# A change to a kernel

A Trainium2 kernel in raw Bass. Each change is traced through the code before it is run; then its result is given, and at the end why.

## The inputs

From the reference program:

~~~python
D_MODEL = 1024
BATCH = 1
SEQ = 1024
DEPTH = 2
DEC_BATCH = 8
DEC_SEQ = 4
PAST_LEN = 512
PAGE_SIZE = 128
HEAD_DIM = 128
N_MIXERS = 2
DIL_GROUPS = ((128, 1), (512, 4), (2048, 16))
N_GROUPS = len(DIL_GROUPS)
HEADS_PER_GROUP = 4
N_HEADS_A = N_GROUPS * HEADS_PER_GROUP
WIDTH_A_QKV = N_HEADS_A * HEAD_DIM
WIDTH_A_OUT = HEADS_PER_GROUP * HEAD_DIM
N_MEM = 256
MEM_HEADS = 4
WIDTH_MEM = MEM_HEADS * HEAD_DIM
N_HEADS_B = 8
WIDTH_B = N_HEADS_B * HEAD_DIM
CONV_W = 4
CHUNK = 64
BRANCH_A = WIDTH_A_OUT + WIDTH_MEM
BRANCH_B = WIDTH_B + WIDTH_MEM
IN_A = 3 * WIDTH_A_QKV + WIDTH_MEM + BRANCH_A
IN_B = 3 * WIDTH_B + 2 * N_HEADS_B + WIDTH_MEM + BRANCH_B
N_LAYERS_A = (DEPTH + 1) // 2
N_LAYERS_B = DEPTH // 2
N_BUCKETS = 32
MAX_EXACT = N_BUCKETS // 2
MAX_DIST = 2048
EPS = 1e-6
NEG = -1e30
SCALE = HEAD_DIM ** -0.5
kernel_name = 'dilated_swa_gated_delta_hybrid_step'
_drawn_inputs = setup_inputs
def setup_inputs(seed: int = 0) -> dict:
    key = jax.random.key(seed)
    ks = iter(jax.random.split(key, 32))
    def nrm(shape, scale):
        return jax.random.normal(next(ks), shape, jnp.float32) * scale
    def win(g):
        return (N_LAYERS_A, DEC_BATCH, min(DIL_GROUPS[g][0], PAST_LEN), HEADS_PER_GROUP, HEAD_DIM)
    mem_shape = (DEPTH, DEC_BATCH, N_MEM, MEM_HEADS, HEAD_DIM)
    dt = jnp.exp(jax.random.uniform(next(ks), (N_LAYERS_B, N_HEADS_B), jnp.float32,
                                    math.log(1e-3), math.log(1e-1)))
    return {
        'x_prompt': nrm((BATCH, SEQ, D_MODEL), 1.0),
        'x_sample': nrm((DEC_BATCH, DEC_SEQ, D_MODEL), 1.0),
        'cache_win_k0': nrm(win(0), 1.0),
        'cache_win_v0': nrm(win(0), 1.0),
        'cache_win_k1': nrm(win(1), 1.0),
        'cache_win_v1': nrm(win(1), 1.0),
        'cache_win_k2': nrm(win(2), 1.0),
        'cache_win_v2': nrm(win(2), 1.0),
        'state_conv': nrm((N_LAYERS_B, DEC_BATCH, CONV_W - 1, 3 * WIDTH_B), 1.0),
        'state_delta': nrm((N_LAYERS_B, DEC_BATCH, N_HEADS_B, HEAD_DIM, HEAD_DIM), 0.1),
        'cache_mem_k': nrm(mem_shape, 1.0),
        'cache_mem_v': nrm(mem_shape, 1.0),
        'mem_prompt': nrm((BATCH, N_MEM, D_MODEL), 1.0),
        'norm_w': 1.0 + nrm((DEPTH, D_MODEL), 0.02),
        'final_norm_w': 1.0 + nrm((D_MODEL,), 0.02),
        'rel_bias': nrm((N_BUCKETS, N_HEADS_A), 0.5),
        'w_in_a': nrm((N_LAYERS_A, D_MODEL, IN_A), D_MODEL ** -0.5),
        'w_out_a': nrm((N_LAYERS_A, BRANCH_A, D_MODEL), BRANCH_A ** -0.5),
        'w_in_b': nrm((N_LAYERS_B, D_MODEL, IN_B), D_MODEL ** -0.5),
        'conv_w': nrm((N_LAYERS_B, CONV_W, 3 * WIDTH_B), CONV_W ** -0.5),
        'a_log': jnp.log(jax.random.uniform(next(ks), (N_LAYERS_B, N_HEADS_B), jnp.float32, 1.0, 16.0)),
        'dt_bias': jnp.log(jnp.expm1(dt)),
        'o_norm_w': 1.0 + nrm((N_LAYERS_B, HEAD_DIM), 0.02),
        'w_out_b': nrm((N_LAYERS_B, BRANCH_B, D_MODEL), BRANCH_B ** -0.5),
        'w_mem_kv': nrm((DEPTH, D_MODEL, 2 * WIDTH_MEM), D_MODEL ** -0.5),
    }
def setup_inputs(seed=0):
    import zlib
    import numpy as np
    out = dict(_drawn_inputs(seed))
    spreads = {}
    factors = {}
    for name, (base, spread) in spreads.items():
        noise = np.random.default_rng([zlib.crc32(name.encode()), seed]).standard_normal(out[name].shape)
        drawn = base * np.exp(spread * noise) if base else spread * noise
        out[name] = jnp.asarray(drawn.astype(out[name].dtype))
    for name, factor in factors.items():
        out[name] = (out[name] * factor).astype(out[name].dtype)
    return out
~~~

## The kernel

This version passes the check below. Parts that the changes do not touch are left out, as marked.

~~~python
import itertools
import math
from contextlib import ExitStack
import numpy as np
import concourse.bass as bass
from concourse import mybir
from concourse.alu_op_type import AluOpType as ALU
F32 = mybir.dt.float32
ACT = mybir.ActivationFunctionType
AX = mybir.AxisListType.X
P = 128
D = 1024
# ... lines 13 to 17 left out
TOK = SEQ + NS
# ... lines 19 to 23 left out
HB = 8
# ... lines 25 to 32 left out
PART = TOK // 3
# ... lines 34 to 88 left out
(M_ID, M_CUM, M_ONE, M_GE, M_GT, M_LEV, M_BLOCK) = (0, 1, 2, 3, 4, 5, 7)
# ... lines 90 to 94 left out
class Chain:
    def __init__(self, nc, eng, name):
        self.eng, self.sem, self.n = eng, nc.alloc_semaphore(name), 0
# ... lines 98 to 114 left out
def build(nc, ins, outs):
# ... lines 116 to 128 left out
    sb = nc.alloc_sbuf_tensor("arena", [P, size], F32)
# ... lines 130 to 141 left out
    mat = lambda m: mats[:, m, :]
# ... lines 143 to 145 left out
    brT = take(12, TOK)
# ... lines 147 to 297 left out
    def tables_copied(pool):
        pool.wait_ge(tab_out, 32)
        pool.dma_start(toep, toep_rows.unsqueeze(1).to_broadcast([3 * H, P, 3 * P])).then_inc(tab_copied, 16)
    def sample_tables_in(pool):
        nc.gpsimd.memset(b2[:, :, :], NEG).then_inc(b2_set, 1)
        for h in range(H):
            pool.dma_start(bias_s[h * NS:(h + 1) * NS].rearrange("p g c -> p (g c)"),
                           sampb[h].unsqueeze(0).to_broadcast([NB, DT, 6 * P])).then_inc(tab_in, 16)
# ... lines 306 to 317 left out
    def _(sp):
# ... lines 319 to 326 left out
        sp.dma_start(wb, norm_w[0].unsqueeze(0).to_broadcast([P, D])).then_inc(w_in, 16)
# ... lines 328 to 432 left out
    def _(dve):
        own = Chain(nc, dve, "in_dve")
# ... lines 435 to 447 left out
        def token_sums(half):
# ... lines 449 to 451 left out
            nc.vector.tensor_tensor(tok_d[:, :, lo:hi], hT[:, KH:KD, HALF + lo:HALF + hi],
                                    hT[:, 0:KH, HALF + lo:HALF + hi], ALU.subtract).then_inc(tok_sums, 1)
# ... lines 454 to 551 left out
    upper = brT[:, 8:12, :].rearrange("p a b -> p (a b)")
    Z_wide = upper[:, 0:NS * P].rearrange("p (n c) -> p n c", c=P)
    Z = [[Z_small[0], Z_wide, Z_small[1]], [Z_mem[:, 0:NB, :], Z_mem[:, NB:2 * NB, :]]]
    def spread(a, g):
# ... lines 556 to 570 left out
    m1_ev, m1_tr, m1_tev = (sem(f"mem1_{n}") for n in ("read", "turned", "turned_read"))
# ... lines 572 to 582 left out
    PER_TASK = NPROD * KH
    NTASK = 2 * NPAIR
    FIRST_TASKS = 4
    TURNS = (6, 6, 8, 0)
    needs = lambda s: {0: 12 * (s // 4) + 4, 1: 12 * (s // 4) + 6, 2: 12 * (s // 4) + 10, 3: 12 * (s // 4) + 12}[s % 4]
    def segments():
        out, at_ = {}, FIRST_TASKS * PER_TASK
        for s in range(NSTAGE):
# ... lines 591 to 593 left out
            for n in range(TURNS[g]):
                out[(s, "turn", n)] = at_, at_ + int(n >= 2 and at_ < end)
                at_ = out[(s, "turn", n)][1]
            first, over = at_, 8 if more else 7
            for u in range(8):
                out[(s, "u", u)] = at_, first + (end - first) * min(u + 1, over) // over
                at_ = out[(s, "u", u)][1]
            out[(s, "tail", 0)] = at_, at_ + ((6 if g == 3 else 10) if more else 0)
            at_ = out[(s, "tail", 0)][1]
            for n in range(4 if g == 3 else 0):
                out[(s, "last", n)] = at_, at_ + int(more)
                at_ = out[(s, "last", n)][1]
# ... lines 606 to 609 left out
        lo, hi = SEG[seg]
# ... lines 611 to 690 left out
    def _(pe):
# ... lines 692 to 776 left out
        def turn_probs(s, u):
# ... lines 778 to 783 left out
            cs = (0, 1) if wide(g, u) else (1,)
            turn(e, [(c, pr[:, x % 2, c * P:(c + 1) * P]) for c in cs])
        def values(s, u):
            g, x, h = s % 4, unit(s, u), s // 4
            e = EBASE[g] + 56 * h + ENT[g] - (8 if g < 3 else 12) + u
            cs = (0, 1) if wide(g, u) else (1,)
# ... lines 790 to 872 left out
    def _(act):
# ... lines 874 to 909 left out
        def exps(s, u):
            g, x = s % 4, unit(s, u)
            c = 0 if wide(g, u) else P
            act.wait_ge(mx_done, x + 1)
            if g == 3:
                nm, l = stat[:, u:u + 1], stat[:, 8 + u:9 + u]
                after(act, p_norm, 8 * (s // 4) + u - 7)
            else:
                o = ow if g else og[0]
                nm, l = o[:, u, E:E + 1], o[:, u, E + 1:E + 2]
            nc.scalar.activation(pr[:, x % 2, c:256], sS[:, x % 2, c:256], ACT.Exp, bias=nm,
                                 accum_out=l).then_inc(p_done, 1)
        for t, i in ALL_FIRST:
            evacuate(t, i)
        for s in range(NSTAGE):
# ... lines 925 to 927 left out
            for u in range(8):
# ... lines 929 to 935 left out
                if s % 4 == 3 and u == 4:
                    act.wait_ge(comb_w, s // 4 * 2 + 1)
                    nc.scalar.activation(wcomb[:, 1, :], wcomb[:, 0, :], ACT.Exp).then_inc(comb_e, 1)
# ... lines 939 to 951 left out
    def _(dve):
        own = Chain(nc, dve, "dve_a")
# ... lines 954 to 986 left out
        def turned(e, dst, w=256, lo=0):
            dve.wait_ge(t_done, e + 1)
            nc.vector.tensor_copy(dst, tB[e % 2][:, lo:lo + w]).then_inc(t_read, 1)
# ... lines 990 to 1108 left out
    def _(pool):
        own = Chain(nc, pool, "pool_a")
# ... lines 1111 to 1130 left out
        def token_rest(half):
# ... lines 1132 to 1134 left out
            nc.gpsimd.tensor_tensor(v, v, hT[:, 0:KH, lo:hi], ALU.subtract).then_inc(tok_rest, 1)
            four = lambda y: y.rearrange("p (a b) c -> p a b c", b=2)
            nc.gpsimd.tensor_tensor(tok_f[:, :, :, lo:hi], four(hT[:, KH:KD, lo:hi]), four(tok_e[:, :, lo:hi]),
                                    ALU.subtract).then_inc(tok_rest, 1)
        def beside(t, i):
            pair, n = t // 2, SUBS[t % 2][1] - SUBS[t % 2][0]
            if i == 4:
                pool.wait_ge(pr_dve, 4 * t + 2)
                pool.wait_ge(pr_act, 4 * t + 3)
                nc.gpsimd.tensor_tensor(w1s1[:, 0:n], w1s1[:, 0:n], u3[:, 0:n], ALU.subtract).then_inc(pr_pool, 1)
# ... lines 1145 to 1196 left out
    vn = [new_4[:, 2, :], new_4[:, 3, :], new_2[:, 1, :]]
# ... lines 1198 to 1217 left out
    (zz, qz, ktd, nsd, nev, std, ssr, smx, sexp, sn, ptv, vd, oc, ob) = (
        sem(f"wa_{n}") for n in ("zeroed", "queries_spread", "turned", "new_scores", "new_read", "scores", "scores_read",
# ... lines 1220 to 1241 left out
    def _(sp):
# ... lines 1243 to 1264 left out
        sp.dma_start(ad[:, 0, :], a_log.to_broadcast([P, HB])).then_inc(gate_in, 16)
        sp.dma_start(ad[:, 1, :], dt_bias.to_broadcast([P, HB])).then_inc(gate_in, 16)
# ... lines 1267 to 1271 left out
    def _(pool):
# ... lines 1273 to 1280 left out
        nc.gpsimd.tensor_copy(spread(0, 1), gathered(0, 1, q_of[0](1))).then_inc(qz, 1)
        pool.wait_ge(t_read, EBASE[4] * H)
        pool.wait_ge(o_read, 8 * NSTAGE)
        pool.dma_start(wb, norm_w[1].unsqueeze(0).to_broadcast([P, D])).then_inc(w_in, 16)
# ... lines 1285 to 1288 left out
        for g in range(2):
            nc.gpsimd.tensor_copy(spread(1, g), gathered(1, g, q_of[1](g))).then_inc(qz, 1)
# ... lines 1291 to 1501 left out
    def _(dve):
        own = Chain(nc, dve, "wa_dve")
# ... lines 1504 to 1550 left out
        def probs_spread(a):
            for part_ in range(2 - a):
# ... lines 1553 to 1556 left out
                for k in range(n):
                    src = b[:, k * P:(k + 1) * P]
                    x = 4 * part_ + k
                    if a:
                        nc.vector.tensor_copy(spread(1, x), gathered(1, x, src)).then_inc(ptv, 1)
# ... lines 1562 to 1565 left out
                    else:
                        nc.vector.tensor_copy(spread(0, x // 2), gathered(0, x // 2, src)).then_inc(ptv, 1)
# ... lines 1568 to 1635 left out
    AT, MT = (take(NT, P) for _ in range(2))
    LT = take(4, P)
    small_at = at[0]
    take(4, P)
    MTd, Md = (sb[:, small_at + o:small_at + o + P].rearrange("p (c e) -> p c e", e=32) for o in (0, P + 16))
    X = {k: upper[:, P * (k - 1):P * k].rearrange("p (c e) -> p c e", e=32) for k in range(FIRST_LEVEL, LEVELS - 1)}
    NBASE = 32 // BASE
    picked = upper[:, 0:4 * (BASE - 1) * NBASE].rearrange("p (c j b) -> p c j b", c=4, b=NBASE)
    below = upper[:, P:2 * P].rearrange("p (a x) -> p a x", x=BASE)
    qsq, ksq = (upper[:, 640 + 512 * i:1152 + 512 * i].rearrange("p (c e) -> p c e", e=P) for i in range(2))
# ... lines 1646 to 1654 stand in the diff
    t1, r_sb, vn = take(2, P), take(2, P), take(2, P)
    S = take(2, P)
    S_of = lambda h, c: S3[(NT * h + c) % 3]
    cst = take(24, NB * (CW - 1))
    cwT = take(CW, 24)
    NG = 66
    beta, lbeta, g_, gc, gl, eg, egl, ekd = (take(NG) for _ in range(8))
    eglu = take(64)
    hd = take(2, 8, NT)
    MQ, ZM = (rbase + 16100, rbase + TOK), (rbase + 16100 + TOK, rbase + 3 * TOK)
    assert at[0] <= MQ[0]
    S3 = [S[:, 0, :], S[:, 1, :], sb[:, ZM[0] + TOK:ZM[0] + TOK + P]]
    mq_of = lambda s: sb[:, MQ[s % 2]:MQ[s % 2] + TOK]
    zm_of = lambda s: sb[:, ZM[s % 2]:ZM[s % 2] + TOK]
    ZO = ((rbase, rbase + 2 * TOK), (rbase + 6 * TOK, rbase + 7 * TOK))
    zo_of = lambda s, i: sb[:, ZO[s % 2][i]:ZO[s % 2][i] + TOK]
    kdec = mkT[:, 0:H, :].rearrange("p a b -> p (a b)").rearrange("p (c e) -> p c e", e=P)
    vb = mv[:, 0:2, :].rearrange("p a b -> p (a b)").rearrange("p (c e) -> p c e", e=P)
    flat = lambda v: v.rearrange("p a b -> p (a b)")
    nconv = sb[:, qs_at:qs_at + 24 * 27].rearrange("p (b r) -> p b r", r=27)
    sd = flat(bias_s).rearrange("p (i t) -> p i t", i=3)
    gate_cols_of = ((0, 384), (384, 768), (768, TOK))
    temps = sb[:, AT_at:AT_at + 3 * 1024]
# ... lines 1678 to 1682 left out
        "parts", "parts_read", "mm", "read", "act", "sums", "conv_turned", "conv_in"))
    GR = ((0, 4), (4, 8))
    NPB = 9
    NWB = 5
    NG_ = 2 * HB
# ... lines 1688 to 1703 stand in the diff
    def p_names(G, s):
        names = [(G + (n in NEXT), n) for n in PREP.get(s, ())]
        if s in level_in:
            names.append((G, level_name(*level_in[s])))
        return [(g, n) for g, n in names if g < NG_]
    def r_names(g, s):
        cl, x = RSLOT[s]
# ... lines 1711 to 1717 stand in the diff
                work += p_names(G, s)
            if s == AT_SS and G + 1 < NG_:
                work.append((G + 1, "ss"))
            if s == AT_OT and G > 1:
                work.append((G - 2, "ot"))
            if G and s in RSLOT:
                work += [(G - 1, n) for n in r_names(G - 1, s)]
    work.append((NG_ - 1, "ot"))
    place, count, read_at = {}, {"act": 0, "dve": 0}, []
    for n, (g, name) in enumerate(work):
# ... lines 1728 to 1731 left out
    (pd, pr_, wk, rd_act, rd_dve, cvd, sild, sqd, hdv, hda, exd, mt0, onm, sqo, fac, tails, sqrt_o, cstep, xzero,
     cvs, spread, base, tap, chosen) = (
        sem(f"b_{n}") for n in (
            "piece_done", "piece_read", "work_done", "work_read_act", "work_read_dve", "convolved", "silu_done",
            "squares_done", "head_dve", "head_act", "exps", "inverse_begun", "outputs_normed", "out_squares",
# ... lines 1737 to 1739 left out
    reads = {"act": rd_act, "dve": rd_dve}
    def left(eng, g, name):
        n = place[(g, name)]
        eng.wait_ge(wk, n + 1)
        return bank[3 + n % NWB]
    def readout(eng, g, name):
        who, v = read_at[place[(g, name)]]
# ... lines 1747 to 1753 stand in the diff
        return slice(32 * i, 32 * i + 32)
    def both(k):
        w, t = 1 << k, P + 16 - (1 << k)
        v = sb[:, small_at + w:small_at + w + 2 * t].rearrange("p (t x) -> p t x", t=2)[:, :, 0:P]
        return v.rearrange("p t (r two w) -> p t r two w", two=2, w=w)[:, :, :, 0, :]
# ... lines 1759 to 1772 left out
    assert starts[-1] == len(units)
    def units_at(G, s, half=None):
        lo = starts[G] + sum(a + b for a, b in slots[G][:s])
        mid, hi = lo + slots[G][s][0], lo + sum(slots[G][s])
# ... lines 1777 to 1784 stand in the diff
    @block.sync
    def _(sp):
        def state_away(h):
            readout(sp, 2 * h + 1, f"su{NT - 1}")
# ... lines 1789 to 1803 left out
    def _(pe):
# ... lines 1805 to 1839 left out
        def gate_sums():
# ... lines 1841 to 1845 left out
            nc.tensor.matmul(bank[6][:, 66:130], mat(M_ONE), unit_g, start=True, stop=True).then_inc(gm2, 1)
# ... lines 1847 to 1852 left out
        def to(g, name, mms):
            o = bank_free(g, name)
            for c, (l, r) in enumerate(mms):
                if r is None:
                    m = nc.tensor.transpose(o[:, c * P:(c + 1) * P], l, ident)
                else:
                    m = nc.tensor.matmul(o[:, c * P:(c + 1) * P], l, r, start=True, stop=True)
            m.then_inc(wk, 1)
# ... lines 1861 to 1872 left out
        def outputs(g):
            pe.wait_ge(onm, g + 1)
            to(g, "ot", [(o_sb[:, c, :], None) for c in range(*GR[g % 2])])
        def norms(g):
            pe.wait_ge(sqd, 2 * (g + 1))
            o = bank_free(g, "ss")
# ... lines 1879 to 1884 left out
        def chunk_step(g, s):
            (q, k_, v) = (qkvT[:, g // 2 % 2, i, :] for i in range(3))
            ch = lambda t: t[:, c * P:(c + 1) * P]
            cl, x = RSLOT[s]
            c = GR[g % 2][0] + cl
            if x == "a" and c:
                readout(pe, g if cl else g - 1, f"su{c - 1}")
                to(g, f"ks{c}", [(ch(k_), S_of(g // 2, c))])
                to(g, f"qs{c}", [(ch(q), S_of(g // 2, c))])
            elif x == "b":
                readout(pe, g, f"zt{LEVELS - 1}")
                readout(pe, g, f"ks{c}" if c else "vt")
# ... lines 1897 to 1912 stand in the diff
                to(G, "kk", [(ch(k_, c), ch(k_, c)) for c in cs])
            elif name == "qk":
                to(G, "qk", [(ch(k_, c), ch(q, c)) for c in cs])
            elif name == "kt":
                to(G, "kt", [(ch(k_, c), None) for c in cs])
            elif name == "vt":
                to(G, "vt", [(ch(v, c), None) for c in cs])
        def matrix_step(G, s):
            cs, lt = range(*GR[G % 2]), LTs[G % 2]
            for g, name in p_names(G, s):
                if name in PREP.get(s, ()):
                    turned(g, name)
            if s in level_in:
                k, x = level_in[s]
                over = [(n, i, quarter(i), quarter(i ^ 1)) for n in range(4) for i in range(4)]
                if x == "x":
                    if k == FIRST_LEVEL:
                        pe.wait_ge(mt0, G + 1)
                    else:
                        readout(pe, G, f"zz{k - 1}")
                    if k < LEVELS - 2:
                        to_blocks(G, f"x{k}", [(i, 16 * n, lt[q, n, q], side(Md[q, n, :], k, 0))
                                               for n, i, q, _ in over])
                    elif k < LEVELS - 1:
                        to_blocks(G, f"x{k}", [(i, 32 * n, lt[o, n, q], Md[o, n, :]) for n, i, q, o in over])
                    else:
                        to_tiles(G, f"x{k}", [((P // 2, P), lt[0:P // 2, n, P // 2:P], M_half[0:P // 2, n, :])
                                              for n in range(4)])
                else:
                    readout(pe, G, f"x{k}")
# ... lines 1943 to 1950 left out
                    else:
                        to_tiles(G, f"zt{k}", [((0, P // 2), X_last[P // 2:P, n, :], MT[P // 2:P, c, P // 2:P])
                                               for n, c in enumerate(cs)])
# ... lines 1954 to 1960 left out
        gate_sums()
        for u in units[(NEARLY + 3) * KD:NORM_AT]:
            unit(*u)
        pe.wait_ge(gev, 3)
# ... lines 1965 to 1974 stand in the diff
            for s in SLOTS:
                if G < NG_:
                    matrix_step(G, s)
                if s == AT_SS and G + 1 < NG_:
                    norms(G + 1)
                if s == AT_OT and G > 1:
# ... lines 1981 to 1989 left out
    def _(act):
# ... lines 1991 to 2033 left out
        def first_tap(g, i):
            h, gr = g // 2, g % 2
            act.wait_ge(pr_, NPB * h + (2 * i + 2 if gr == 0 else 7 + i))
            nc.scalar.activation(qkvT[:, h % 2, i, gr * 512:(gr + 1) * 512], xpad[:, i, gr * 512:gr * 512 + 512],
# ... lines 2038 to 2044 stand in the diff
            act.wait_ge(hdv, 3 * g + 1)
            nc.scalar.activation(w[:, LK, :], w[:, RK, :], ACT.Ln).then_inc(hda, 1)
        def out_roots(g):
# ... lines 2048 to 2057 stand in the diff
            readout(act, G, "kk")
            if G:
                act.wait_ge(base, NBS * (G - 1) + 1)
            for i in range(4):
                q = quarter(i)
                nc.scalar.copy(picked[q].rearrange("p c j b -> p c b j"),
                               LTs[G % 2][q, :, q].rearrange("p c (b j) -> p c b j", j=BASE)[:, :, :, 1:]).then_inc(chosen, 1)
        def chunk_step(g, s):
            h, w = g // 2, hd[:, g // 2 % 2]
            cl, x = RSLOT[s]
            c = GR[g % 2][0] + cl
            if x == "a" and c:
                b = left(act, g, f"qs{c}")
                nc.scalar.activation(t1[:, c % 2, :], b[:, 0:P], ACT.Copy, scale=eg[:, col(c, h)]).then_inc(rd_act, 1)
            elif x == "b":
                b = left(act, g, f"tr{c}")
                nc.scalar.copy(vn[:, c % 2, :], b[:, 0:P]).then_inc(rd_act, 1)
            elif x == "c":
                if not cl:
                    act.wait_ge(hdv, 3 * g + 3)
                readout(act, g, f"av{c}")
                nc.scalar.activation(junk_s, o_sb[:, c, :], ACT.Square, scale=w[:, RQ, c:c + 1],
                                     accum_out=w[:, SO, c:c + 1]).then_inc(sqo, 1)
# ... lines 2081 to 2083 left out
        nc.scalar.activation(ad[:, 0, :], ad[:, 0, :], ACT.Exp)
# ... lines 2085 to 2088 left out
        nc.scalar.activation(gt[2], gt[1], ACT.Exp, scale=-1.0).then_inc(ge, 1)
# ... lines 2090 to 2094 left out
        nc.scalar.activation(beta, lbeta, ACT.Exp)
        nc.scalar.activation(eg, gc, ACT.Exp)
        nc.scalar.activation(egl, gl, ACT.Exp)
        nc.scalar.activation(eglu, eglu, ACT.Exp)
        nc.scalar.activation(ekd, ekd, ACT.Exp).then_inc(ge, 1)
# ... lines 2100 to 2102 left out
            piece(0, j)
        act.wait_ge(ge, 3)
        norm_roots(0)
        norm_logs(0)
        silu(0, 2)
# ... lines 2108 to 2114 stand in the diff
        silu(1, 2)
        piece(*third)
        for G in range(NG_ + 1):
            for s in SLOTS:
                if G < NG_:
                    if s == AT_CHOICE and G + 1 < NG_:
                        choose_blocks(G + 1)
                if s == AT_ROOTS:
                    if G > 1:
                        out_roots(G - 2)
                    if G + 1 < NG_:
# ... lines 2126 to 2135 stand in the diff
                    piece(*u)
                if s == AT_LOGS and G + 1 < NG_:
                    norm_logs(G + 1)
                if 0 < G < NG_ - 1 and s == 0:
                    silu(G + 1, 2)
                if G + 2 < NG_ and s in silu_at:
                    silu(G + 2, silu_at[s])
                if G + 2 < NG_ and s in TAP_AT:
                    first_tap(G + 2, TAP_AT[s])
    @block.vector
    def _(dve):
        own = Chain(nc, dve, "b_dve")
# ... lines 2148 to 2165 left out
            else:
                stepped[0] += 1
                x.then_inc(cstep, 1)
        wide4 = lambda v: v.unsqueeze(1).to_broadcast([P, 4, P])
        bk = lambda b: b[:, :].rearrange("p (c i) -> p c i", i=P)
# ... lines 2171 to 2196 stand in the diff
            dve.wait_ge(sqrt_o, g + 1)
            own(nc.vector.reciprocal(w[:, SO, :], w[:, SO, :]))
            nc.vector.tensor_tensor(w[:, SO, :], w[:, SO, :], w[:, RQ, :], ALU.mult).then_inc(fac, 1)
        def outputs(g):
            b = left(dve, g, "ot")
            nc.vector.tensor_scalar(brT[:, g // 2, g % 2 * 512:(g % 2 + 1) * 512], b[:, :], onw, None,
# ... lines 2203 to 2226 stand in the diff
            for g, name in p_names(G, s):
                if name in PREP.get(s, ()):
                    turned(g, name)
            if s in level_in:
                k, x = level_in[s]
                hi = P // 2
                b = left(dve, G, level_name(k, x))
                if x == "x" and k < LEVELS - 2:
# ... lines 2235 to 2237 left out
                    nc.vector.tensor_tensor(sides(X[k], k, 0),
                                            b[:, 0:64].rearrange("p (c r w) -> p c r w", c=4, w=1 << k),
                                            m.unsqueeze(1).to_broadcast([P, 4] + list(m.shape[1:])),
                                            ALU.mult).then_inc(rd_dve, 1)
                elif x == "x" and k < LEVELS - 1:
                    nc.vector.tensor_copy(flat(X[k]), b[:, 0:P]).then_inc(rd_dve, 1)
                elif x == "x":
                    nc.vector.tensor_copy(X_last[hi:P, :, :],
                                          b[hi:P, 0:256].rearrange("p (c w) -> p c w", c=4)).then_inc(rd_dve, 1)
                elif k < LEVELS - 2:
                    nc.vector.tensor_tensor(both(k), both(k),
                                            b[:, 0:P].rearrange("p (t r w) -> p t r w", t=2, w=1 << k),
                                            ALU.subtract).then_inc(rd_dve, 1)
                elif k < LEVELS - 1:
                    dve.wait_ge(spread, G + 1)
                    for i, v in ((1, M_half[quarter(1), :, quarter(0)]), (2, MT[quarter(2), cs, quarter(3)]),
                                 (0, MT[quarter(0), cs, quarter(1)])):
                        z = nc.vector.tensor_scalar(v, b[quarter(i), 0:P].rearrange("p (c e) -> p c e", c=4),
                                                    -1.0, None, ALU.mult)
                    z.then_inc(rd_dve, 1)
                else:
                    nc.vector.tensor_scalar(MT[0:hi, cs, hi:P], b[0:hi, 0:256].rearrange("p (c w) -> p c w", c=4),
# ... lines 2260 to 2265 stand in the diff
                                .to_broadcast([P, 4 * (BASE - 1), NBASE, BASE])).then_inc(base, 1)
        def base_step(G, n):
            j = BASE - 1 - n
            done = NBS * G + 1 + 2 * n
            rows_ = spread_rows.rearrange("p (c j b e) -> p c j b e", c=4, b=NBASE, e=BASE)[:, :, j - 1, :, 0:j]
# ... lines 2271 to 2273 left out
            nc.vector.tensor_tensor(t, rows_, m[:, :, :, j:j + 1].to_broadcast([P, 4, NBASE, j]), ALU.mult).then_inc(base, 1)
            dve.wait_ge(base, done + 1)
            nc.vector.tensor_tensor(m[:, :, :, 0:j], m[:, :, :, 0:j], t, ALU.subtract).then_inc(base, 1)
# ... lines 2277 to 2279 left out
        def chunk_step(g, s):
            h, w = g // 2, hd[:, g // 2 % 2]
            cl, x = RSLOT[s]
            c = GR[g % 2][0] + cl
# ... lines 2284 to 2290 stand in the diff
                if c:
                    readout(dve, g, f"qs{c}")
                    nc.vector.tensor_tensor(o_sb[:, c, :], b[:, 0:P], t1[:, c % 2, :], ALU.add).then_inc(rd_dve, 1)
                else:
                    nc.vector.tensor_copy(o_sb[:, c, :], b[:, 0:P]).then_inc(rd_dve, 1)
                b = left(dve, g, f"su{c}")
                if c:
                    if c == 2 and h:
                        dve.wait_ge(s_out, 16 * h)
                    nc.vector.scalar_tensor_tensor(out=S_of(h, c + 1), in0=S_of(h, c),
                                                   scalar=egl[:, col(c, h)], in1=b[:, 0:P], op0=ALU.mult,
                                                   op1=ALU.add).then_inc(rd_dve, 1)
                else:
                    nc.vector.tensor_copy(S_of(h, 1), b[:, 0:P]).then_inc(rd_dve, 1)
        def gate_rows_read():
# ... lines 2306 to 2309 left out
            for p0 in (0, 2):
                dve.wait_ge(gpd, p0 + 1)
                after(dve, gpr, p0)
                if p0:
                    nc.vector.tensor_copy(gate_rows[2][:, 256:384].rearrange("p (r t) -> p r t", r=H),
                                          bank[7][:, 256:288].unsqueeze(1).to_broadcast([P, H, NS]))
                n = 384 - 64 * p0
                nc.vector.tensor_copy(gate_rows[p0][:, 0:n], bank[5 + p0][:, 0:n]).then_inc(gpr, 1)
        def gates():
# ... lines 2319 to 2331 left out
            own(nc.vector.tensor_tensor(gt[5][:, :, HB:2 * HB], gt[5][:, :, HB:2 * HB],
                                        ad[:, 0, :].unsqueeze(1).to_broadcast([P, 9, HB]), ALU.mult))
            own(nc.vector.tensor_scalar(gt[5][:, :, 0:HB], gt[5][:, :, 0:HB], -1.0, None, ALU.mult))
            for src, dst in ((0, lbeta), (HB, g_)):
                own(nc.vector.tensor_copy(dst[:, 0:64].rearrange("p (n h) -> p n h", h=HB),
                                          gt[5][:, 0:NT, src:src + HB]))
                own(nc.vector.tensor_tensor(sel[:, 0:2, :], gt[5][:, NT, src:src + HB].rearrange("p (a b) -> p a b", b=H),
                                            mats[:, M_HSEL, 0:H].unsqueeze(1).to_broadcast([P, 2, H]), ALU.mult))
# ... lines 2340 to 2344 left out
        def gate_sums_read():
            dve.wait_ge(gm2, 1)
            own(nc.vector.tensor_copy(gc, bank[5][:, 0:66]))
            own(nc.vector.tensor_copy(gl, bank[6][:, 0:66]))
            own(nc.vector.tensor_copy(eglu, bank[6][:, 66:130]))
            nc.vector.tensor_tensor(ekd, gl, gc, ALU.subtract).then_inc(gev, 1)
# ... lines 2351 to 2357 left out
                gate_sums_read()
        norm_inverses(0)
        for w in range(CW):
            conv(1, 0, w)
# ... lines 2362 to 2371 stand in the diff
        for n in range(EARLY_STEPS):
            base_step(0, n)
        for G in range(NG_ + 1):
            for s in SLOTS:
                if G < NG_:
                    matrix_step(G, s)
                if s == AT_OT and G > 1:
# ... lines 2379 to 2381 left out
                if s == AT_INV:
# ... lines 2383 to 2386 left out
                if s == AT_FACTORS and G + 1 < NG_:
                    factors(G + 1)
                if G < NG_ and s in STEPS:
                    first = EARLY_STEPS + sum(n for t, n in STEPS.items() if t < s)
                    for n in range(first, first + STEPS[s]):
                        base_step(G, n)
                    if first + STEPS[s] == BASE - 1:
                        base_turned(G)
                if G + 1 < NG_:
                    if s == AT_ROWS:
                        base_rows(G + 1)
                    elif s in STEPS_BEFORE:
                        first = sum(n for t, n in STEPS_BEFORE.items() if t < s)
                        for n in range(first, first + STEPS_BEFORE[s]):
                            base_step(G + 1, n)
                if G + 2 < NG_ and s in conv_at:
                    conv(G + 2, *conv_at[s])
# ... lines 2404 to 2406 left out
    def _(pool):
        own = Chain(nc, pool, "b_pool")
# ... lines 2409 to 2430 left out
        def squares(g, i):
            cs = slice(GR[g % 2][0] * P, GR[g % 2][1] * P)
# ... lines 2433 to 2437 left out
        def scale_outputs(g):
            cs = slice(*GR[g % 2])
# ... lines 2440 to 2443 left out
        def spread_diagonals(G):
# ... lines 2445 to 2449 left out
            x.then_inc(spread, 1)
# ... lines 2451 to 2463 left out
        for G in range(NG_ + 1):
# ... lines 2465 to 2574 left out
    def _(act):
        def piece(j):
# ... lines 2577 to 2583 left out
            cs = slice(part_ * PART, part_ * PART + n)
# ... lines 2585 to 2617 left out
    def _(dve):
        own = Chain(nc, dve, "m_dve")
# ... lines 2620 to 2629 left out
        def turned(s, u):
            x = 8 * s + u
            dve.wait_ge(tn2, x + 1)
            nc.vector.tensor_copy(pT2[:, x % 2, :], bank[5 + x % 2][:, 0:256]).then_inc(tr2, 1)
# ... lines 2634 to 2699 left out
    LTs, ATs, Ms, Xs, rs, vns, os_, t1s, KSr = (take(2, P) for _ in range(9))
# ... lines 2701 to 2732 left out
    (zz, zd, qz, qd, ktd, std, ssr, smx, sexp, sn, ptv, vd, oc, ob) = (
        sem(f"wb_{n}") for n in ("zeroed", "deltas_zeroed", "queries_spread", "deltas_spread", "turned", "scores", "scores_read", "max",
# ... lines 2735 to 2742 left out
    def spread(v):
# ... lines 2744 to 2810 left out
    def _(pool):
# ... lines 2812 to 2822 left out
        pool.dma_start(wb, final_w.unsqueeze(0).to_broadcast([P, D])).then_inc(w_in, 16)
# ... lines 2824 to 2828 left out
        for g in range(2):
            nc.gpsimd.tensor_copy(spread(Zm[g]), gathered(qms)).then_inc(qz, 1)
        pool.wait_ge(zd, 4)
        for i in range(2):
            for t in range(2):
                nc.gpsimd.tensor_copy(spread(Zd[i][t]), gathered(tl(sd[:, 1 - i, :], t))).then_inc(qd, 1)
# ... lines 2835 to 3043 left out
    def _(act):
        own = Chain(nc, act, "d_act_own")
# ... lines 3046 to 3052 left out
        for t in range(LAST):
# ... lines 3054 to 3077 left out
            elif s == SEXP:
                v = S_m.rearrange("p a b -> p (a b)")
                act.wait_ge(smx, 1)
                nc.scalar.activation(v, v, ACT.Exp, bias=sm_[:, 0:1], scale=1.0, accum_out=sm_[:, 1:2]).then_inc(sexp, 1)
# ... lines 3082 to 3111 left out
    def _(dve):
        own = Chain(nc, dve, "wb_dve")
# ... lines 3114 to 3153 left out
        for t in range(LAST):
# ... lines 3155 to 3159 left out
            if s == ("key", 0):
                dve.wait_ge(dac, 1)
                nc.vector.reciprocal(sw[:, :, 0:2], sw[:, :, 0:2]).then_inc(du, 1)
            elif s == ("key", 2):
# ... lines 3164 to 3167 left out
                nc.vector.tensor_tensor(sw[:, :, 6:7], sw[:, :, 6:7], gt2(lbeta), ALU.add).then_inc(ddv, 1)
# ... lines 3169 to 3173 left out
            elif s == ("key", 3):
                dve.wait_ge(dpe, 3)
                own(nc.vector.tensor_tensor(LTs[:, :, :], rows2(bank[B7], 0), wide2(M_SGT), ALU.add))
                nc.vector.tensor_tensor(ATs[:, :, :], rows2(bank[B7], 256), wide2(M_SGE), ALU.add).then_inc(du, 1)
# ... lines 3178 to 3181 left out
            elif s == ("key", 5):
# ... lines 3183 to 3186 left out
                nc.vector.tensor_tensor(MTs[:, :, :], wide2(M_ID), MTs[:, :, :], ALU.subtract).then_inc(ddv, 1)
# ... lines 3188 to 3190 left out
            elif s == ("z", 0):
                dve.wait_ge(dpe, 6)
                nc.vector.tensor_tensor(MTs[:, :, :], MTs[:, :, :], rows2(bank[B5], 0), ALU.subtract).then_inc(ddv, 1)
# ... lines 3194 to 3210 left out
            elif s == ("probs", 0):
                w = turns[s]
                dve.wait_ge(ktd, w + 1)
                for g in range(2):
                    nc.vector.tensor_copy(spread(Zm[g]), gathered(bank[BK0 + w % 2][:, g * P:(g + 1) * P])).then_inc(ptv, 1)
# ... lines 3216 to 3269 left out
        nc.vector.reciprocal(stat[:, 32 + NT:33 + NT], stat[:, 16 + NT:17 + NT]).then_inc(er, 1)
# ... lines 3271 to 3297 left out
~~~

## The check

Each version is built for the chip and then run in the instruction-level simulator with its race detector on. The run must end, and the outputs must be finite and agree with the reference within bounds. A version can fail by a data race, a semaphore race, a deadlock, NaN or inf, wrong values, a read of memory that it has not written, or a refusal by the build. The simulator fills memory that was never written with NaN and refuses most reads of bytes that still belong to an earlier tile.

## Change 1, to the kernel above

~~~diff
--- before.py
+++ after.py
@@ -1646,9 +1646,10 @@
     M_half = upper[:, 1664:1920].rearrange("p (c e) -> p c e", e=P // 2)
     X_last = upper[:, 1920:2176].rearrange("p (c e) -> p c e", e=P // 2)
     spread_rows = upper[:, 2176:2176 + 4 * (BASE - 1) * 32]
-    LTs = [LT, upper[:, 3072:3584].rearrange("p (c e) -> p c e", e=P)]
-    to_logs, to_roots = (v.rearrange("p (t n) -> p t n", t=2)
-                         for v in (upper[:, 3584:3584 + 128], sb[:, small_at + 384:small_at + 512]))
+    spare = brT[:, HB - 1, 0:1024].rearrange("p (i c e) -> p i c e", i=2, e=P)
+    LTs = [LT, spare[:, 0]]
+    ATs = [AT[:, 0:4, :], AT[:, 4:8, :], spare[:, 1]]
+    to_logs, to_decays, minus_eg = (sb[:, small_at + 304 + 64 * i:small_at + 368 + 64 * i] for i in range(3))
     junk_s, junk_p = take(P), take(1)
     conv_t = take(NS).rearrange("p (b t) -> p b t", t=DT)
     o_sb = take(NT, P)
@@ -1688,16 +1689,16 @@
     RSLOT = {0: (0, "a"), 1: (0, "b"), 2: (0, "c"), 4: (1, "a"), 5: (1, "b"), 6: (1, "c"),
              8: (2, "a"), 9: (2, "b"), 10: (2, "c"), 12: (3, "a"), 13: (3, "b"), 14: (3, "c")}
     SLOTS = range(16)
-    PREP = {6: ("kt",), 9: ("ra", "rl"), 11: ("qk", "kk"), 15: ("vt",)}
-    NEXT = ("rl", "kk")
+    PREP = {5: ("ra",), 7: ("kt",), 8: ("kk",), 9: ("qk",), 15: ("vt",)}
+    NEXT = ("ra", "kk", "qk")
     LEVEL_SLOTS = {(3, "x"): 4, (3, "z"): 5, (4, "x"): 6, (4, "z"): 7, (5, "x"): 10, (5, "z"): 12, (6, "x"): 13, (6, "z"): 14}
-    AT_ROWS = 13
-    STEPS_BEFORE = {14: 1, 15: 1}
-    STEPS = {0: 1, 1: 2, 2: 1, 3: 1}
+    AT_ROWS = 11
+    STEPS_BEFORE = {13: 1, 14: 1, 15: 1}
+    STEPS = {0: 1, 1: 1, 2: 1, 3: 1}
     NBS = 1 + 2 * (BASE - 1)
     EARLY_STEPS = sum(STEPS_BEFORE.values())
-    AT_EXPS, AT_CHOICE = 9, 11
-    AT_SS, AT_ROOTS, AT_INV, AT_LOGS, AT_FACTORS, AT_OT = 3, 4, 5, 6, 7, 8
+    AT_EXPS, AT_CHOICE = 7, 9
+    AT_SS, AT_ROOTS, AT_INV, AT_LOGS, AT_FACTORS, AT_OT = 1, 2, 3, 4, 5, 8
     level_in = {s: level for level, s in LEVEL_SLOTS.items()}
     def level_name(k, x):
         return f"x{k}" if x == "x" else f"zz{k}" if k < LEVELS - 1 else f"zt{k}"
@@ -1711,7 +1712,7 @@
         c = GR[g % 2][0] + cl
         return {"a": (f"ks{c}", f"qs{c}") if c else (), "b": (f"tr{c}",), "c": (f"av{c}", f"su{c}")}[x]
     reader_of = lambda n: "act" if n == "ss" or n[:2] in ("qs", "tr") else "dve"
-    work = [(0, "ss"), (0, "rl"), (0, "kk")]
+    work = [(0, "ss"), (0, "ra"), (0, "kk"), (0, "qk")]
     for G in range(NG_ + 1):
         for s in SLOTS:
             if G < NG_:
@@ -1747,7 +1748,7 @@
         eng.wait_ge(reads[who], v)
     col = lambda c, h: slice(c * HB + h, c * HB + h + 1)
     hcols = lambda v, h: v[:, h:64:HB]
-    RQ, RK, LK, NC_, KD_, BI, RW, SO = range(8)
+    RQ, RK, LK, QN, KN, KD_, BI, SO = range(8)
     def sides(v, k, b):
         return v.rearrange("p c (r two w) -> p c r two w", two=2, w=1 << k)[:, :, :, b, :]
     def quarter(i):
@@ -1777,8 +1778,8 @@
         return units[lo if half != 1 else mid:mid if half == 0 else hi]
     def ended(us):
         return [(h, j) for h, j, k in us if k == KD - 1]
-    TAP_AT = {0: 0, 4: 1, 11: 2}
-    conv_at = {1: (0, 1), 3: (0, 2), 4: (0, 3), 5: (1, 1), 7: (1, 2), 8: (1, 3), 12: (2, 1), 14: (2, 2), 15: (2, 3)}
+    TAP_AT = {0: 0, 6: 1, 11: 2}
+    conv_at = {1: (0, 1), 3: (0, 2), 4: (0, 3), 7: (1, 1), 9: (1, 2), 10: (1, 3), 12: (2, 1), 13: (2, 2), 15: (2, 3)}
     silu_at = {12: 0, 13: 1}
     layer_b = ExitStack()
     block = layer_b.enter_context(nc.Block())
@@ -1897,16 +1898,13 @@
                 to(g, f"tr{c}", [(MT[:, c, :], r_sb[:, c % 2, :] if c else vb[:, c, :])])
             elif x == "c":
                 readout(pe, g, f"tr{c}")
-                to(g, f"av{c}", [(AT[:, c, :], vn[:, c % 2, :])])
+                to(g, f"av{c}", [(ATs[g % 3][:, cl, :], vn[:, c % 2, :])])
                 to(g, f"su{c}", [(kdec[:, c, :], vn[:, c % 2, :])])
         def turned(G, name):
             h, cs = G // 2, range(*GR[G % 2])
             q, k_, v = (qkvT[:, h % 2, i, :] for i in range(3))
             ch = lambda t, c: t[:, c * P:(c + 1) * P]
-            if name == "rl":
-                pe.wait_ge(hdv, 3 * G + 2)
-                to(G, "rl", [(hd[:, h % 2, RW, c:c + 1].to_broadcast([P, P]), None) for c in cs])
-            elif name == "ra":
+            if name == "ra":
                 to(G, "ra", [(gc[:, col(c, h)].to_broadcast([P, P]), None) for c in cs])
             elif name == "kk":
                 pe.wait_ge(sild, 3 * (G + 1))
@@ -1965,10 +1963,11 @@
         norms(0)
         for u in units[NORM_AT:PER_HEAD + KD]:
             unit(*u)
-        turned(0, "rl")
+        turned(0, "ra")
         for u in units[PER_HEAD + KD:PER_HEAD + 2 * KD]:
             unit(*u)
         turned(0, "kk")
+        turned(0, "qk")
         for u in units[PER_HEAD + 2 * KD:PER_HEAD + AHEAD]:
             unit(*u)
         for G in range(NG_ + 1):
@@ -2038,7 +2037,7 @@
                                  ACT.Copy, scale=cwT[:, 0, i * HB + h:i * HB + h + 1]).then_inc(tap, 1)
         def norm_roots(g):
             b = left(act, g, "ss")
-            nc.scalar.activation(hd[:, g // 2 % 2, RQ:RQ + 2, slice(*GR[g % 2])],
+            nc.scalar.activation(hd[:, g // 2 % 2, QN:KN + 1, slice(*GR[g % 2])],
                                  b[:, 0:8].rearrange("p (a b) -> p a b", a=2), ACT.Sqrt, bias=epsc).then_inc(rd_act, 1)
         def norm_logs(g):
             w = hd[:, g // 2 % 2, :, slice(*GR[g % 2])]
@@ -2048,10 +2047,11 @@
             w = hd[:, g // 2 % 2, SO, slice(*GR[g % 2])]
             act.wait_ge(sqo, 4 * (g + 1))
             nc.scalar.activation(w, w, ACT.Sqrt, scale=1.0 / E, bias=epsc).then_inc(sqrt_o, 1)
-        def exps(G, name, buf, lo):
-            readout(act, G, name)
+        def exps(G):
+            readout(act, G, "ra")
+            act.wait_ge(hdv, 3 * G + 2)
             for n, c in enumerate(range(*GR[G % 2])):
-                i = nc.scalar.activation(buf[:, lo + n, :], buf[:, lo + n, :], ACT.Exp,
+                i = nc.scalar.activation(ATs[G % 3][:, n, :], ATs[G % 3][:, n, :], ACT.Exp,
                                          bias=hd[:, G // 2 % 2, BI, c:c + 1])
             i.then_inc(exd, 1)
         def choose_blocks(G):
@@ -2108,7 +2108,7 @@
         first, second, third = ended(units[PER_HEAD:PER_HEAD + AHEAD])
         piece(*first)
         silu(1, 0)
-        exps(0, "rl", LT, 0)
+        exps(0)
         piece(*second)
         silu(1, 1)
         choose_blocks(0)
@@ -2126,10 +2126,8 @@
                         norm_roots(G + 1)
                 if G and s in RSLOT:
                     chunk_step(G - 1, s)
-                if s == AT_EXPS and G < NG_:
-                    exps(G, "ra", AT, GR[G % 2][0])
-                if s == AT_EXPS + 1 and G + 1 < NG_:
-                    exps(G + 1, "rl", LTs[(G + 1) % 2], 0)
+                if s == AT_EXPS and G + 1 < NG_:
+                    exps(G + 1)
                 if G == NG_ and s == 15:
                     out_roots(NG_ - 1)
                 for u in ended(units_at(G, s)):
@@ -2171,26 +2169,24 @@
         group = lambda g: (g // 2, slice(*GR[g % 2]))
         def norm_inverses(g):
             h, cs = group(g)
-            w = hd[:, h % 2, RQ:RQ + 2, cs]
+            w = hd[:, h % 2, :, cs]
             readout(dve, g, "ss")
-            nc.vector.reciprocal(w, w).then_inc(hdv, 1)
+            nc.vector.reciprocal(w[:, RQ:RK + 1, :], w[:, QN:KN + 1, :]).then_inc(hdv, 1)
         def factors(g):
             h, cs = group(g)
             w = hd[:, h % 2, :, cs]
-            both_of = lambda v: v[:, :, h:64:HB][:, :, cs]
+            f = lambda v: hcols(v, h)[:, cs]
             dve.wait_ge(hda, g + 1)
             dve.wait_ge(hdv, 3 * g + 1)
-            nc.vector.tensor_tensor(w[:, BI:RW + 1, :], w[:, LK:LK + 1, :].to_broadcast([P, 2, 4]), both_of(to_logs),
-                                    ALU.add).then_inc(hdv, 1)
-            nc.vector.tensor_tensor(w[:, NC_:KD_ + 1, :], w[:, RK:RK + 1, :].to_broadcast([P, 2, 4]),
-                                    both_of(to_roots), ALU.mult)
+            nc.vector.scalar_tensor_tensor(out=w[:, BI, :], in0=w[:, LK, :], scalar=2.0, in1=f(to_logs),
+                                           op0=ALU.mult, op1=ALU.add).then_inc(hdv, 1)
+            own(nc.vector.tensor_tensor(w[:, KD_, :], w[:, RK, :], w[:, RK, :], ALU.mult))
+            nc.vector.tensor_tensor(w[:, KD_, :], w[:, KD_, :], f(to_decays), ALU.mult)
             nc.vector.tensor_scalar(w[:, RQ, :], w[:, RQ, :], SCALE, None, ALU.mult).then_inc(hdv, 1)
         def head_terms():
-            nc.vector.tensor_scalar(to_logs[:, 0, :], gc[:, 0:64], -1.0, None, ALU.mult)
-            nc.vector.tensor_tensor(to_logs[:, 1, :], gc[:, 0:64], lbeta[:, 0:64], ALU.add)
-            nc.vector.tensor_copy(to_roots[:, 1, :], ekd[:, 0:64])
-            own(nc.vector.scalar_tensor_tensor(out=to_roots[:, 0, :], in0=beta[:, 0:64], scalar=-1.0, in1=eg[:, 0:64],
-                                               op0=ALU.mult, op1=ALU.mult))
+            nc.vector.tensor_tensor(to_logs, lbeta[:, 0:64], gc[:, 0:64], ALU.subtract)
+            nc.vector.tensor_tensor(to_decays, beta[:, 0:64], ekd[:, 0:64], ALU.mult)
+            own(nc.vector.tensor_scalar(minus_eg, eg[:, 0:64], -1.0, None, ALU.mult))
         def out_factors(g):
             h, cs = group(g)
             w = hd[:, h % 2, :, cs]
@@ -2203,24 +2199,21 @@
                                     ALU.mult).then_inc(rd_dve, 1)
         def turned(G, name):
             h, cs = group(G)
-            lt, factors_of = LTs[G % 2], hd[:, h % 2]
+            lt, at_, factors_of = LTs[G % 2], ATs[G % 3], hd[:, h % 2]
             b = left(dve, G, name)
-            if name == "rl":
-                nc.vector.tensor_tensor(lt, bk(b), wide4(mat(M_GT)), ALU.add).then_inc(rd_dve, 1)
-            elif name == "ra":
-                nc.vector.tensor_tensor(AT[:, cs, :], bk(b), wide4(mat(M_GE)), ALU.add).then_inc(rd_dve, 1)
+            if name == "ra":
+                nc.vector.tensor_tensor(at_, bk(b), wide4(mat(M_GE)), ALU.add).then_inc(rd_dve, 1)
             elif name == "kk":
-                dve.wait_ge(exd, 2 * G + 1)
-                nc.vector.tensor_tensor(lt, lt, bk(b), ALU.mult).then_inc(rd_dve, 1)
+                dve.wait_ge(exd, G + 1)
+                nc.vector.tensor_tensor(lt, at_, bk(b), ALU.mult).then_inc(rd_dve, 1)
             elif name == "qk":
-                dve.wait_ge(exd, 2 * G + 2)
-                nc.vector.tensor_tensor(AT[:, cs, :], AT[:, cs, :], bk(b), ALU.mult).then_inc(rd_dve, 1)
+                nc.vector.tensor_tensor(at_, at_, bk(b), ALU.mult).then_inc(rd_dve, 1)
             elif name == "kt":
                 dve.wait_ge(hdv, 3 * G + 3)
                 nc.vector.tensor_tensor(kdec[:, cs, :], bk(b), factors_of[:, KD_, cs].unsqueeze(2)
                                         .to_broadcast([P, 4, P]), ALU.mult).then_inc(rd_dve, 1)
             elif name == "vt":
-                nc.vector.tensor_tensor(vb[:, cs, :], bk(b), hcols(beta, h)[:, cs].unsqueeze(2)
+                nc.vector.tensor_tensor(vb[:, cs, :], bk(b), factors_of[:, KN, cs].unsqueeze(2)
                                         .to_broadcast([P, 4, P]), ALU.mult).then_inc(rd_dve, 1)
         def matrix_step(G, s):
             h, cs = group(G)
@@ -2260,6 +2253,8 @@
                                             -1.0, None, ALU.mult).then_inc(rd_dve, 1)
         def base_rows(G):
             dve.wait_ge(chosen, 4 * (G + 1))
+            if G:
+                dve.wait_ge(spread, G)
             nc.vector.tensor_copy(Md, mats[:, M_HSEL, 64:96].unsqueeze(1).to_broadcast([P, 4, 32]))
             nc.vector.transpose(spread_rows.rearrange("p (a b e) -> p a b e", b=NBASE, e=BASE),
                                 picked.rearrange("p c j b -> p (c j) b").unsqueeze(3)
@@ -2284,7 +2279,7 @@
             if x == "a" and c:
                 readout(dve, g, "vt")
                 b = left(dve, g, f"ks{c}")
-                nc.vector.scalar_tensor_tensor(out=r_sb[:, c % 2, :], in0=b[:, 0:P], scalar=w[:, NC_, c:c + 1],
+                nc.vector.scalar_tensor_tensor(out=r_sb[:, c % 2, :], in0=b[:, 0:P], scalar=minus_eg[:, col(c, h)],
                                                in1=vb[:, c, :], op0=ALU.mult, op1=ALU.add).then_inc(rd_dve, 1)
             elif x == "c":
                 b = left(dve, g, f"av{c}")
@@ -2362,10 +2357,11 @@
         dve.wait_ge(ge, 3)
         head_terms()
         factors(0)
-        turned(0, "rl")
+        turned(0, "ra")
         for w in range(CW):
             conv(1, 1, w)
         turned(0, "kk")
+        turned(0, "qk")
         for w in range(CW):
             conv(1, 2, w)
         base_rows(0)
~~~

### Trace

**Step 1, hunks in order.**
- H1: `LTs[1]` moves from `upper[3072:3584]` to `brT[:, 7, 0:512]`. `ATs` becomes three buffers: two halves of `AT`, and `brT[:, 7, 512:1024]`. `to_logs`, `to_decays` and `minus_eg` sit at `small_at`+304, +368 and +432.
- H2: `PREP`, `NEXT`, `AT_ROWS`, the step tables and `AT_*` move; "rl" goes.
- H3: the initial `work` is ss, ra, kk, qk.
- H4: `hd` rows become RQ, RK, LK, QN, KN, KD_, BI, SO.
- H5: tap and conv slots move.
- H6, H7: PE reads `ATs[g % 3]`, and its prologue emits ra, kk, qk.
- H8 to H10: ACT writes roots to QN:KN; one `exps` per group, `exd` +1.
- H11, H12: DVE factors, `head_terms` and `turned` are rewritten.
- H13: `base_rows` waits on `spread`.
- H14, H15: `r_sb` uses `minus_eg`; the DVE prologue follows.

**Step 2, the algebra.** Let n be the norm of k and r = 1/n. BI is `2*LK + lbeta - gc`, so each entry of `ATs` is exp(gc_i − gc_j)·r_j²·beta_j. `vb` is v·n, and `r_sb` is `ks * (-eg) + vb`, the old right side divided by beta·r. The solved `vn` is therefore the old one divided by beta·r. `av` multiplies it by r²·beta, leaving r times the old `vn`, as needed. `kdec` carries r²·beta·ekd, which matches. The formula agrees.

**Step 3, the diagonal in lt.** The mask was `M_GT`; `lt` now comes from the `M_GE` product, so its diagonal is nonzero. Does anything read it? `base_step` uses `j - 1, :, 0:j`, strictly off the diagonal. Small levels multiply `lt[q, n, q]` with one side of `Md`, then DVE multiplies by a mask. Between the two sides row and column differ, so no diagonal term enters the kept part. Level 5 uses `lt[o, n, q]` and level 6 uses `lt[0:P // 2, n, P // 2:P]`, both off the diagonal. It is harmless, provided the unseen mask keeps only the opposite side, as a level update needs.

**Step 4, space.** `both(k)` ends at `small_at`+288−w and `Md` ends at +272. The new tables take 304 to 496 of 512. `spare` is 1024 = 2·4·128. The `take` calls are unchanged, so the assert against `MQ[0]` is too.

**Step 5, brT row 7.** `outputs(g)` writes row g//2, hence row 7 for g = 14 and 15. `outputs(14)` runs at G = 16 slot 8 and covers `LTs[1]`, last used by group 15 at G = 15 slot 13 (x6), whose result DVE has read. `outputs(15)` covers `ATs[2]`, used by groups 2, 5, 8, 11 and 14. The last reader is av of group 14 at G = 15 slot 14, already read by DVE. Group 15 uses `ATs[0]`. Other users of row 7 during this block are not visible.

**Step 6, lifetimes of ATs.** ra(g) is written at iteration g−1 slot 5. The same buffer's group g−3 ends with av at iteration g−2 slot 14, which DVE itself waited for. Group 3 writes at G = 2 slot 5; group 0's last av is at G = 1 slot 14. Three buffers suffice. ACT exponentiates at slot 7 after `readout(act, G, "ra")` and `hdv` 3G+2. DVE kk at slot 8 waits `exd` G+1; qk at slot 9 follows on the same queue. PE reads at iteration g+1, after `readout(pe, g, f"zt{LEVELS - 1}")`, a later `rd_dve` value than qk.

**Step 7, hd rows.** `hdv` per group: reciprocal 3g+1, BI 3g+2, RQ 3g+3. The `own` guards KD_ before its second multiply, and `kt` waits 3G+3. QN and KN are rewritten for g+4 at iteration g+3 slot 2. KN's last reader is vt(g) at iteration g slot 15, and ACT has waited on later `rd_dve` counts such as av by then. The freed RQ row of group G−3 was consumed by `out_factors` one iteration earlier.

**Step 8, read order on ACT.** `work` at slot 1 places ss before tr. ACT, however, reads tr at slot 1 (`chunk_step`, "b") and ss at slot 2 (`AT_ROOTS`). If the table counts K+1 for ss and K+2 for tr0 at G = 1, real completion is tr0 at K+1 and ss at K+2. So `readout(dve, g, "ss")` can pass before the square root is done. Is that a race at slot 3? PE at slot 2 waits `readout(pe, g, "tr0")`, K+2, before av0. DVE at slot 2 waits `left(dve, g, "av0")` before reaching `norm_inverses` at slot 3. K+2 is reached only once `norm_roots` is finished, so the order holds through PE. Bank reuse: with ss at n, tr0, av0, su0 and x3 are n+1 to n+4, and ks1 at n+5 reuses the ss bank after PE already waited K+2. At G = 0 no tr exists. G = 2 repeats with tr4. At G = 15 and 16 there is no ss. The counts cross, but no access escapes.

**Step 9, other read orders.** DVE takes p_names, the level, ot, then chunk work, as `work` does. The prologue order ss, ra, kk, qk is the same on PE, and DVE reads ra, kk, qk.

**Step 10, base rows.** `base_rows(G+1)` at slot 11 rewrites `Md`. PE's last printed read is x5 at slot 10, whose result DVE took. The pool's reading is covered by the added `dve.wait_ge(spread, G)`. zz5 at slot 12 has its operands in lines left out; a product with `MTd` would be untouched. Steps: 3 before plus 4 is 7 = BASE−1 if BASE is 8, and the old tables gave 2+5. `base_turned` lands at slot 3, before x3. `choose_blocks(G+1)` at slot 9 follows kk at slot 8.

**Step 11, deadlock.** Chain in iteration G: ss 1, roots 2, inverses 3, logs 4, factors 5, exps 7, kk 8, choice 9, rows 11. Each consumer lies in a later slot. kk(G+1) needs `sild` 3(G+2), completed by `silu(G+1, 2)` at slot 0. Convs for part 1 end at slot 10, before silu at 13; tap 6 precedes conv 7. In the prologue `exps(0)` needs DVE's ra, which needs `norm_logs(0)`, issued earlier. The pool's placement of squares and spread is left out.

**Step 12, first data.** PE ra(0) reads `gc` with only `pe.wait_ge(gev, 3)` ahead; the `gev` increment in `gate_sums_read` follows `gc`'s write. Whether that is the third is not printed, though banks 5 and 6 also need it. `AT` is now written before the loop and overlaps `temps`; `LT`, also inside `temps`, was already written at that point.

**Step 13, weighing.** No printed line gives a certain fault. The riskiest access is DVE's reading of QN:KN after a crossed count, ordered by PE's `readout` of tr before av and by `left` of av. What remains is unseen use of `temps`, row 7 or the pool's slots. The forecast is that the version passes.

Verdict before the run: it passes the check (chance of passing: 77 in 100).

### Result

The version passed the check. It also gave the right result on a Trainium2 chip.

## Why change 1 passed

A near version failed with a data race:

~~~text
RaceCondition: Single-core race (core 0)
WRITE(arena) without proper synchronization with prior op READ(arena) which is Pool instruction #282, but this WRITE is only synchronized with Pool instructions through #280.
Prior Instruction I-18993 :  PL TensorTensor wait:S[b_work_read_dve]>=9 out=[dt.float32@arena_set+20352:[[53200, 128], [1, 256]]] in=[dt.float32@arena_set+45699:[[53200, 128], [32, 4], [0, 2], [1, 32]], dt.float32@arena_set+1664:[[53200, 128], [0, 4], [1, 2], [0, 32]]] op=AluOpType.mult 
Current Instruction I-16994 : DVE TensorCopy wait:S[b_blocks_chosen]>=8 out=[dt.float32@arena_set+45699:[[53200, 128], [1, 128]]] in=[dt.float32@arena_set+1728:[[53200, 128], [0, 4], [1, 32]]] 
~~~

From that version to this one:

~~~diff
--- before.py
+++ after.py
@@ -2254,4 +2254,6 @@
         def base_rows(G):
             dve.wait_ge(chosen, 4 * (G + 1))
+            if G:
+                dve.wait_ge(spread, G)
             nc.vector.tensor_copy(Md, mats[:, M_HSEL, 64:96].unsqueeze(1).to_broadcast([P, 4, 32]))
             nc.vector.transpose(spread_rows.rearrange("p (a b e) -> p a b e", b=NBASE, e=BASE),
~~~

The weakest place is the early rewrite of `Md`. `AT_ROWS` moves from 13 to 11. In the earlier kernel `base_rows(G + 1)` came after slot 12, where the level-5 "z" branch runs `dve.wait_ge(spread, G + 1)`, so Pool had already finished with group G's `Md`. At slot 11 that wait lies ahead, and `base_rows` waited only for `chosen`, which ACT increments and which orders nothing on Pool.

The added `dve.wait_ge(spread, G)` restores the order: called with G = 1, it waits for spread 1, the completion of group 0's spreading.

The near version's message shows the gap. DVE's copy waits `b_blocks_chosen` >= 8 = 4·(1+1), so it is `base_rows(1)`. Pool's multiply waits `b_work_read_dve` >= 9. The ninth DVE read is zz4 of group 0: ra, kk, qk, x3, the next ra, zz3, x4, kt, zz4. Both instructions touch arena offset 45699, which is `Md`. The multiply is likely in `spread_diagonals(0)`, whose body is mostly left out. The rule comes from the message and the code: a rewrite needs a wait that covers every earlier reader on another engine.

The trace in hindsight. The forecast was right. Step 10 decided it: it put `base_rows(G+1)` at slot 11 and closed Pool's reading with the added wait, though it did not say that the old protection was the slot 12 wait. One step is false, in its labels only: the diff has sixteen hunks, and step 1 miscounts from H11 on. H11 is ACT's loop calling `exps(G + 1)`, the DVE factors, `head_terms` and `turned` are H12 and H13, `base_rows` is H14, and `r_sb` and the DVE prologue are H15 and H16. Nothing later rests on these numbers. Step 8 was ranked riskiest; its crossed ACT count recounts correctly and is closed through PE's `readout` of tr0 and DVE's `left` of av0. Steps 3, 5, 10, 11 and 12 leaned on left-out lines: the level mask, other users of row 7, zz5's operands, Pool's placement and the third `gev` increment. The passing run settles these doubts for the simulator, and the correct chip result agrees.

To carry over. When a buffer's rewrite is moved to an earlier slot, look for waits between the new and old places that ordered it after another engine's reads, and check that an equivalent wait with the right group count now stands before the write.
